# A change to a kernel

A Trainium2 kernel in raw Bass. Each change is traced through the code before it is run; then its result is given, and at the end why.

## The inputs

From the reference program:

~~~python
D_MODEL = 1024
BATCH = 1
SEQ = 256
DEPTH = 2
N_MIXERS = 2
N_HEADS = 8
HEAD_DIM = D_MODEL // N_HEADS
DIFF_HALF = HEAD_DIM // 2
MOBA_BLOCK = 256
MOBA_TOPK = 3
Q_BLOCK = 128
D_FF = -(-8 * D_MODEL // (3 * 256)) * 256
N_BUCKETS = 32
MAX_EXACT = N_BUCKETS // 2
MAX_DISTANCE = 2048
N_MOBA_LAYERS = (DEPTH + 1) // 2
N_DIFF_LAYERS = DEPTH // 2
RMS_EPS = 1e-6
NEG_INF = -1e30
DEPTH_2 = 1
D_MIX = D_MODEL
D_POOL = D_MIX // 2
D_LRU = D_MIX - D_POOL
POOL_WINDOWS = (2, 4, 8, 16)
N_POOL_GROUPS = len(POOL_WINDOWS)
POOL_GROUP_WIDTH = D_POOL // N_POOL_GROUPS
LRU_HEADS = 8
LRU_BLOCK = D_LRU // LRU_HEADS
CONV_WIDTH = 4
LRU_C = 8.0
D_FF_2 = 4 * D_MODEL
PLE_DIM = 256
D_IN_PROJ = D_POOL + D_LRU + D_LRU
_drawn_inputs = setup_inputs
def setup_inputs(seed=0):
    out = dict(first_inputs(seed))
    for name, value in second_inputs(seed + 1).items():
        if name != "x":
            out[name + "_2"] = value
    return out
def setup_inputs(seed=0):
    import zlib
    import numpy as np
    out = dict(_drawn_inputs(seed))
    spreads = {}
    factors = {'pool_b_2': 8.0,
     'pool_scale_2': 3.873,
     'conv_b_2': 8.0,
     'gate_a_b_2': 64.0,
     'gate_x_b_2': 64.0,
     'norm_ple_g_2': 36.693,
     'b_ple_gate_2': 200.0}
    for name, (base, spread) in spreads.items():
        noise = np.random.default_rng([zlib.crc32(name.encode()), seed]).standard_normal(out[name].shape)
        drawn = base * np.exp(spread * noise) if base else spread * noise
        out[name] = __import__('jax').numpy.asarray(drawn.astype(out[name].dtype))
    for name, factor in factors.items():
        out[name] = (out[name] * factor).astype(out[name].dtype)
    return out
~~~

## The kernel

This version passes the check below. Parts that the changes do not touch are left out, as marked.

~~~python
import math
from contextlib import ExitStack
import numpy as np
import concourse.bass as bass
from concourse import mybir
F32 = mybir.dt.float32
F32R = mybir.dt.float32r
BF16 = mybir.dt.bfloat16
ACT = mybir.ActivationFunctionType
ALU = mybir.AluOpType
AX_X = mybir.AxisListType.X
P = 128
D = 1024
KT = D // P
S = 256
ST = S // P
HALF_D = D // 2
DEPTH = 2
HEADS = 8
HD = D // HEADS
HALF = HD // 2
D_FF = -(-8 * D // (3 * 256)) * 256
# ... lines 23 to 28 left out
D_MIX_HALF = D // 2
# ... lines 30 to 34 left out
LRU_BLOCK = 64
D_FF_2 = 4 * D
# ... lines 37 to 40 left out
FRONT, BACK = slice(0, SLAB // 2), slice(SLAB // 2, SLAB)
# ... lines 42 to 51 left out
PLE_PROJ = MLP + 2 * UP_CHUNKS
PLE_GATE = PLE_PROJ + 1
N_SLABS = PLE_GATE + 4
# ... lines 55 to 58 left out
MISC = 3
FF_ACC = [4, 5, 6, 7]
OP_ACC = [[0, 1, 4, 7], [1, 2, 4, 7]]
FF_FIRST = [acc[0:2] for acc in OP_ACC]
FF_GATE = [2, 0]
FF_UP = [first[0] for first in FF_FIRST]
FF_FREE = [first[1] for first in FF_FIRST]
QK_TOKENS, QK_TURNED = [4, 5], [6, 7]
# ... lines 67 to 73 stand in the diff
BY_HALF = [(0, 0), (1, 0), (0, 1), (1, 1)]
Z_NEED = {0: (2, 4)}
T_BASE = [0, 2, 4, 6, 8, 12, 16]
ROW_C = 6 * DEPTH * KT
ROW_SUBLN = ROW_C + KT
ROWS_A = ROW_SUBLN + 1
R_NORM, R_MIX, R_MLP, R_PLE, R_CONV_W, R_CONV_B, R_GA_B, R_GX_B, R_L, R_POOL_B, R_POOL_S = (
# ... lines 81 to 85 left out
ADA = [(0, FIRST_TWO[m // 4], m % 4, (m + 1) % 3, m // 4) for m in range(8)]
ADA += [(0, G_A + c3, kp, c3, c3) for kp in range(4) for c3 in range(3)]
ADA += [(l, g, kp, j % 3, SLOT_COLS if l else SLOT_GF) for j, (l, g, kp) in enumerate(
    [(l, g, kp) for i, later in enumerate(FFN_MODS)
     for l, g, kp in [(1, later, kp) for kp in range(4)] + [(0, G_F, i)]] + [(0, G_F, 3)])]
ADA += [(1, g, kp, (kp + 1) % 2, slot) for g, slot in ((G_A, SLOT_GA), (SC_F, SLOT_COLS), (G_F, SLOT_GF)) for kp in range(4)]
FIRST_MODS = 8
TURN_CHUNKS = (3, 5, 8)
ADA_LATER, ADA_GA, ADA_SCF, ADA_GF = 20, 36, 40, 44
BY_TENSOR = ((5, 0), (5, 1), (7, 1))
def summed(m, k=0):
    return 2 * m + k - sum(block < (m, k) for block in BY_TENSOR)
def ada_turn(m):
# ... lines 99 to 104 stand in the diff
        self.first = first
    def __add__(self, k):
        return Slab(self.first + k)
    @property
    def raw_place(self):
        return self.first % RAW
    @property
# ... lines 112 to 117 left out
    def bank(self):
# ... lines 119 to 137 left out
def build(nc, x, c, rel_bias, ada_w, ada_b, norm_g, moba_w_qkv, moba_w_o, diff_w_qkv, diff_w_o, diff_lambda,
# ... lines 139 to 141 left out
    V, A, T, G = nc.vector, nc.scalar, nc.tensor, nc.gpsimd
# ... lines 143 to 145 left out
    with ExitStack() as ctx:
        def sb(name, shape, dt=F32):
            return ctx.enter_context(nc.sbuf_tensor(name, shape, dt))
        def sem(name):
            return ctx.enter_context(nc.semaphore(name))
# ... lines 151 to 153 left out
        ada_raw = sb("ada_raw", [P, ADA_RING - 1, 2, D])
        ada_sum = sb("ada_sum", [P, 3, D])
        xt = sb("xt", [P, ST, D])
        yg = sb("yg", [P, ST, D])
        grow = sb("grow", [P, D])
        h_hi = sb("h_hi", [P, KT, S], F32R)
        h_lo = sb("h_lo", [P, KT, S], F32R)
# ... lines 161 to 167 left out
        bias = sb("bias", [P, HEADS, S])
# ... lines 169 to 176 left out
        diag = sb("diag", [P, ST, P])
# ... lines 178 to 181 left out
        ssy = sb("ssy", [P, 4, ST, 2])
        vary = sb("vary", [P, 4, ST])
        rmsy = sb("rmsy", [P, 4, ST])
        rsy = sb("rsy", [P, 4, ST])
        ssx = sb("ssx", [P, 8, ST, 2])
        varx = sb("varx", [P, 8, ST])
        rmsx = sb("rmsx", [P, 8, ST])
        rsx = sb("rsx", [P, 8, ST])
        hss = sb("hss", [P, 4])
        hrms = sb("hrms", [P, 4])
        hrs = sb("hrs", [P, 4])
        maxes = sb("maxes", [P, 2, 4])
# ... lines 194 to 199 stand in the diff
        neg_lam = sb("neg_lam", [P, 1])
        subln = sb("subln", [P, 1])
        rel_rows = sb("rel_rows", [N_BUCKETS, HEADS])
        rel_t = sb("rel_t", [HEADS, N_BUCKETS])
        inv_t = sb("inv_t", [P, MAX_WINDOW])
        lruc = sb("lruc", [P, 8, CT])
        pool_bs = sb("pool_bs", [P, CT])
        line = silu_g[0:HEADS].rearrange("p a b -> p (a b)")[:, 0:LINE]
        junk = [t[:].rearrange("p a b -> p (a b)") for t in (silu_g, hid)]
        rowsA, rowsB = (hid[:].rearrange("p a b -> p (a b)")[:, n * P:(n + 1) * P] for n in range(2))
        def hidden_parts(chunk):
            at = slice(4 + 2 * (chunk - 1), 6 + 2 * (chunk - 1))
            return (hid_hi[:], hid_lo[:]) if chunk == 0 else (o_hi[:, at], o_lo[:, at])
        ada_hi, ada_lo = (o[:].rearrange("p a b -> p (a b)")[:, 0:D] for o in (o_hi, o_lo))
        def gate_split(b, c):
            if b % 2:
                return ada_hi[:, c * HALF_D:(c + 1) * HALF_D], ada_lo[:, c * HALF_D:(c + 1) * HALF_D]
# ... lines 217 to 219 left out
        def ada_place(p):
            return ada_raw[:, p] if p < 2 else yg[:]
# ... lines 222 to 228 left out
        mult = gate_r
        bias_flat = bias[:].rearrange("p a b -> p (a b)")
# ... lines 231 to 233 left out
        pool_d = grow[:].rearrange("p (t s) -> p t s", t=CT)
# ... lines 235 to 237 left out
        up = yg[:].rearrange("p a b -> p (a b)")[:, 0:CT * (PADW + S)].rearrange("p (t s) -> p t s", t=CT)
        proj = bias_flat[:, 0:ST * D].rearrange("p (t d) -> p t d", t=ST)
        out_tok = ada_raw[:, 0]
        brow = ada_raw[:, 1, 0]
        bias_row = yg[:, 0]
        ps = ctx.enter_context(nc.psum_tensor("ps", [P, 8, 512], F32))
        def half(c):
            return slice(c * HALF_D, (c + 1) * HALF_D)
        def tokens(t):
            return slice(t * P, (t + 1) * P)
        def turned_tile(t, c):
            return yg[:, t, half(c)].rearrange("p (f s) -> p f s", f=4)
        def h_part(h, t, c):
            return h[:, 4 * c:4 * c + 4, tokens(t)]
        slab_loaded = [sem(f"slab_loaded_{i}") for i in range(RAW)]
        slab_hi, slab_lo, slab_done = sem("slab_hi"), sem("slab_lo"), sem("slab_done")
        front_hi, front_lo = sem("front_hi"), sem("front_lo")
        first_mods = [sem(f"first_mods_{i}") for i in range(FIRST_MODS)]
        ada_loaded = [sem(f"ada_loaded_{i}") for i in range(ADA_RING)]
        ada_acc, ada_reduced, mod_ready, gain_ready = (
            sem(n) for n in ("ada_acc", "ada_reduced", "mod_ready", "gain_ready"))
        gate_hi_ready, gate_lo_ready = sem("gate_hi_ready"), sem("gate_lo_ready")
        ada_hi_ready, ada_lo_ready = sem("ada_hi_ready"), sem("ada_lo_ready")
        rows_loaded, x_loaded = sem("rows_loaded"), sem("x_loaded")
        rowsA_loaded = sem("rowsA_loaded")
        gate_rows_loaded, row_step, row_ready = sem("gate_rows_loaded"), sem("row_step"), sem("row_ready")
        final_row_loaded, brow_loaded = sem("final_row_loaded"), sem("brow_loaded")
        ident_step, const_ready, diag_zero = sem("ident_step"), sem("const_ready"), sem("diag_zero")
        tab_turned, tab_ready, c_ready = sem("tab_turned"), sem("tab_ready"), sem("c_ready")
        rel_turned, rel_ready, line_zero, line_ready, line_stored, bias_loaded = (
            sem(n) for n in ("rel_turned", "rel_ready", "line_zero", "line_ready", "line_stored", "bias_loaded"))
        acc_done = sem("acc_done")
        ysq_done, y_var, y_rms, y_rstd, y_gained = (
            sem(n) for n in ("ysq_done", "y_var", "y_rms", "y_rstd", "y_gained"))
        x_ready, xsq_done, x_var, x_rms, x_rstd = (
            sem(n) for n in ("x_ready", "xsq_done", "x_var", "x_rms", "x_rstd"))
        xs_ready, diag_ready, turned, t_ready, t_act_ready, hi_ready, h_ready = (
            sem(n) for n in ("xs_ready", "diag_ready", "turned", "t_ready", "t_act_ready", "hi_ready", "h_ready"))
        first_done, tok_ready, tok_turned = sem("first_done"), sem("tok_ready"), sem("tok_turned")
        direct_done = sem("direct_done")
        rstd_spread, rstd_ready = sem("rstd_spread"), sem("rstd_ready")
        lru_turned, lru_a, conv_first, scaled_bias = sem("lru_turned"), sem("lru_a"), sem("conv_first"), sem("scaled_bias")
        qkv_out, s_done, s_biased, s_max, s_negmax, s_exp, s_rsum, s_mixed, p_ready = (
            sem(n) for n in ("qkv_out", "s_done", "s_biased", "s_max", "s_negmax", "s_exp", "s_rsum",
                             "s_mixed", "p_ready"))
        pt_done, pt_ready, pv_done, o_hi_ready, o_ready = (
            sem(n) for n in ("pt_done", "pt_ready", "pv_done", "o_hi_ready", "o_ready"))
        head_sq, head_rms, head_rstd, head_scaled, head_turned = (
            sem(n) for n in ("head_sq", "head_rms", "head_rstd", "head_scaled", "head_turned"))
        silu_ready, hid_ready, hid_hi_ready, hid_lo_ready = (
            sem(n) for n in ("silu_ready", "hid_ready", "hid_hi_ready", "hid_lo_ready"))
        relu_ready = sem("relu_ready")
        lam_step, lam_exp = sem("lam_step"), sem("lam_exp")
        lruc_exp, lruc_step = sem("lruc_exp"), sem("lruc_step")
        mix_out, conv_step, gates_done, gates_out, lru_exp, lru_step, lru_mult, lru_scan = (
            sem(n) for n in ("mix_out", "conv_step", "gates_done", "gates_out", "lru_exp",
                             "lru_step", "lru_mult", "lru_scan"))
        pads_zero, pool_step, pool_done, pool_mm, pool_out, gelu_ready, lru_ready = (
            sem(n) for n in ("pads_zero", "pool_step", "pool_done", "pool_mm", "pool_out", "gelu_ready",
                             "lru_ready"))
        mix_hi, mix_ready = sem("mix_hi"), sem("mix_ready")
# ... lines 299 to 305 stand in the diff
        def first_mod_place(m):
            if 3 <= m < 6:
                return raw[:, m - 3].rearrange("p (k n) -> p k n", k=2)
            if m == 7:
                return bias[:].rearrange("p a b -> p (a b)").rearrange("p (k n) -> p k n", k=2)
            return ada_place(ADA[m][3])
        def wait_acc(engine, a, t, c, slab):
            if t == 1 and c == 1:
                engine.wait_ge(slab_done, slab + 1)
# ... lines 315 to 327 left out
        def on_all(v, at):
            return bass.AP(v.tensor, at, [[0, P], [1, D]])
        block = ctx.enter_context(nc.Block())
        @block.sync
        def _(sp):
            def load(n, src, parts):
                if n.first >= RAW:
                    sp.wait_ge(slab_lo, n.plus(1 - RAW))
                else:
                    if n.first + 3 == BY_TENSOR[0][0]:
                        sp.wait_ge(direct_done, 1)
                    else:
                        sp.wait_ge(ada_acc, summed(n.first + 4))
                sp.dma_start(parts(raw[:, n.raw_place]), src).then_inc(slab_loaded[n.raw_place], 16)
            def load_two(n, w, h, second):
                sp.wait_ge(slab_lo, n.plus(1 - RAW))
                for g in range(2):
                    src = w.rearrange("(h k p) n -> p h k n", p=P, k=4)[:, h, :, g * second:g * second + 256]
                    sp.dma_start(as_halves(raw[:, n.raw_place])[:, :, g * 256:(g + 1) * 256], src)                        .then_inc(slab_loaded[n.raw_place], 16)
            sp.dma_start(rowsA[0:ROW_C, :], ada_b.rearrange("l (t p) -> (l t) p", p=P)).then_inc(rowsA_loaded, 16)
            sp.dma_start(rowsA[ROW_C:ROW_C + KT, :], row_tiles(c[0])).then_inc(rowsA_loaded, 16)
            sp.dma_start(rowsA[ROW_SUBLN:ROWS_A, :], diff_subln_g).then_inc(rowsA_loaded, 16)
            sp.dma_start(rel_rows[:], rel_bias).then_inc(rel_loaded, 16)
            def first_mod(m):
                if m == 6:
                    sp.wait_ge(ada_acc, summed(1))
                sp.dma_start(first_mod_place(m), rows(ada_w[0][:, ds(ADA[m][1] * D, D)], ADA[m][2])).then_inc(first_mods[m], 16)
            first_mod(0)
            first_mod(1)
            sp.dma_start(xt[:], x[0].rearrange("(t p) d -> p t d", p=P)).then_inc(x_loaded, 16)
# ... lines 358 to 371 left out
            for r, n, src in vectors:
                sp.dma_start(rowsB[r:r + n, :], src).then_inc(rows_loaded, 16)
            first_mod(6)
            first_mod(7)
            for l in range(DEPTH):
                for j in range(PAIRS):
                    n = Slab(ATTN[l] + 3 * j)
                    for t in range(3):
                        if l and j == 0 and t < 2:
                            load_two(n + t, w_qkv[l], t, D)
                        else:
                            load(n + t, cols(w_qkv[l], j * 256 + t * D), as_cols)
# ... lines 384 to 393 left out
                if l == 0:
                    sp.dma_start(lam_in[:], bass.AP(diff_lambda.tensor, 0, [[0, P], [HALF, 4], [1, HALF]]))\
                        .then_inc(lam_loaded, 16)
            sp.wait_ge(diag_zero, 1)
            late = [(p_in, p_2[0, 0].rearrange("(t p) d -> p t d", p=P)),
                    (small_w[:, 2], pool_w_2[0].rearrange("g c d -> c g d"))]
            for g, w in enumerate((gate_a_w_2, gate_x_w_2)):
                for hh in range(2):
                    at = slice(hh * LRU_BLOCK, (hh + 1) * LRU_BLOCK)
                    late.append((small_w[at, g, :, at], w[0].rearrange("(t h) i j -> h i t j", h=2)[hh]))
            assert len(late) == N_LATE
            for dst, src in late:
                sp.dma_start(dst, src).then_inc(late_loaded, 16)
# ... lines 407 to 411 left out
            for s, col in enumerate((0, 256, 1024, 1280)):
# ... lines 413 to 416 left out
            for h in range(2):
                load(Slab(MLP + h), w[:, h, :, 0:HALF_D], as_halves)
# ... lines 419 to 422 left out
            load(Slab(MLP + 2 * UP_CHUNKS - 2), rows(w_down_2[0], UP_CHUNKS - 2), as_rows)
            sp.wait_ge(mix_ready, 2)
            sp.dma_start(grow[:], on_all(norm_final_g_2, 0)).then_inc(final_row_loaded, 16)
            sp.dma_start(brow, on_all(b_ple_gate_2, 0)).then_inc(brow_loaded, 16)
            load(Slab(MLP + 2 * UP_CHUNKS - 1), rows(w_down_2[0], UP_CHUNKS - 1), as_rows)
            load(Slab(PLE_PROJ), rows(w_ple_proj_2[0], 0), as_rows)
            gate_w = row_halves(w_ple_gate_2[0])
# ... lines 430 to 436 stand in the diff
        def _(pool):
            def load_ada(m):
                l, g, kp, place, _ = ADA[m]
                if m == FIRST_MODS:
                    pool.wait_ge(direct_done, 2)
                pool.wait_ge(ada_acc, summed(max(ada_last(m) + 1, min(m - 2, FIRST_MODS))))
                pool.dma_start(ada_place(place), rows(ada_w[l][:, ds(g * D, D)], kp)).then_inc(ada_loaded[place], 16)
            def load_gate_rows(b):
# ... lines 445 to 449 left out
                pool.dma_start(grow[:], on_all(norm_g, (4 * l + k) * D)).then_inc(gate_rows_loaded, 16)
                pool.dma_start(bias_row, on_all(ada_b, (6 * l + g) * D)).then_inc(gate_rows_loaded, 16)
# ... lines 452 to 466 left out
            pool.dma_start(bias[:], bass.AP(line_dram.tensor, 0, [[1, P], [LINE, HEADS], [1, S]])).then_inc(bias_loaded, 16)
# ... lines 468 to 470 left out
            for m in range(FIRST_MODS, len(ADA)):
                if m == FIRST_MODS + 2:
                    pool.wait_ge(h_ready, 4)
                elif m == ADA_LATER + 2:
                    pool.wait_ge(h_ready, 8)
                load_ada(m)
                for b, last in enumerate((ADA_LATER - 1, ADA_GA + 1, ADA_GA + 3, len(ADA) - 1)):
# ... lines 478 to 482 left out
        def _(pe):
            def three(out_ap, hi_s, lo_s, hi_m, lo_m, start, stop):
                T.matmul(out_ap, hi_s, hi_m, start=start, stop=False, skip_group_check=True)
                T.matmul(out_ap, hi_s, lo_m, start=False, stop=False, skip_group_check=True)
                return T.matmul(out_ap, lo_s, hi_m, start=False, stop=stop, skip_group_check=True)
            def col_slab(n, bank=None, meanwhile=None, z=None):
                pe.wait_ge(front_lo, n.plus(1))
                wh, wl = as_cols(w_hi[:, n.place]), as_cols(w_lo[:, n.place])
                bank = n.bank if bank is None else bank
                first = 0
                if z is not None:
                    first = 4
                    pe.wait_ge(hi_ready, 4 * z + Z_NEED[z][0])
                    for o in range(2):
                        to, cs = ps[:, bank, o * S:(o + 1) * S], slice(o * P, o * P + P)
# ... lines 498 to 502 left out
                    for o in range(2):
                        to, cs = ps[:, bank, o * S:(o + 1) * S], slice(o * P, o * P + P)
# ... lines 505 to 507 left out
                for k in range(first, KT):
                    if k == KT // 2:
                        pe.wait_ge(slab_lo, n.plus(1))
                    for o in range(2):
                        cs = slice(o * P, o * P + P)
# ... lines 513 to 516 left out
                last.then_inc(slab_done, 1)
            def first_two(n, z, banks, turn_second):
                for t in range(ST):
                    for s in range(2):
                        if t == 0:
                            pe.wait_ge(front_lo, n.plus(s + 1))
                        wh, wl = as_halves(w_hi[:, (n + s).place]), as_halves(w_lo[:, (n + s).place])
# ... lines 524 to 544 left out
                        if t == 1:
                            last.then_inc(slab_done, 1)
                    if t == 0:
                        last.then_inc(first_done, 1)
            def v_slab(n, meanwhile=None):
                pe.wait_ge(front_lo, n.plus(1))
                wh, wl = as_cols(w_hi[:, n.place]), as_cols(w_lo[:, n.place])
# ... lines 552 to 559 left out
                last.then_inc(slab_done, 1)
            def row_part(n, banks, parts, t, c, first, stop):
                hi, lo = parts
                wh, wl = as_rows(w_hi[:, n.place]), as_rows(w_lo[:, n.place])
# ... lines 564 to 569 left out
            def row_slab(n, banks, parts, first, meanwhile=None):
# ... lines 571 to 575 left out
                last.then_inc(slab_done, 1)
# ... lines 577 to 579 left out
            def row_last_two(n, banks, parts, parts_next, wait_next, meanwhile=None, at=None):
                for t in range(ST):
                    for c in range(2):
                        last = row_part(n, banks, parts, t, c, False, False)
                        if t == 1 and c == 1:
                            last.then_inc(slab_done, 1)
# ... lines 586 to 595 left out
                last.then_inc(slab_done, 1)
# ... lines 597 to 651 left out
            def direct(bank, m, ks, first):
                pe.wait_ge(first_mods[m], 16)
                for k in ks:
                    at = 2 * ADA[m][2] + k
# ... lines 656 to 680 left out
            for l in range(DEPTH):
# ... lines 682 to 777 left out
                def reduce_tile(t):
                    ts, to = slice(t * P, (t + 1) * P), ps[:, MISC, 2 * t:2 * t + 2]
# ... lines 780 to 831 left out
            for t in range(ST):
                last = T.matmul(ps[:, RSTD_BANK, tokens(t)], ones[:], diag[:, t], start=True, stop=True)
# ... lines 834 to 864 left out
            for chunk in range(2, UP_CHUNKS):
                n = Slab(MLP + 2 * chunk - 2)
                if chunk == UP_CHUNKS - 3:
                    for o in range(2):
                        for t in range(ST):
# ... lines 870 to 878 left out
            pe.wait_ge(hid_lo_ready, H0 + UP_CHUNKS - 1)
            row_last_two(n, FF_ACC, hidden_parts((UP_CHUNKS - 2) % 3), hidden_parts((UP_CHUNKS - 1) % 3),
                         lambda: pe.wait_ge(hid_lo_ready, H0 + UP_CHUNKS))
            pe.wait_ge(p_lo_ready, 1)
            n = Slab(PLE_PROJ)
            for t, c in BY_TILE:
                last = row_part(n, PROJ_BANKS, (o_hi[:, 0:2], o_lo[:, 0:2]), t, c, True, True)
# ... lines 886 to 914 stand in the diff
                if n.first >= N_SLABS:
                    return
                act.wait_ge(slab_loaded[n.raw_place], 16 * n.loads)
                if n.first >= RING:
                    act.wait_ge(slab_done, n.plus(1 - RING))
                A.activation(w_hi[:, n.place, FRONT], raw[:, n.raw_place, FRONT], ACT.Copy).then_inc(front_hi, 1)
                A.activation(w_hi[:, n.place, BACK], raw[:, n.raw_place, BACK], ACT.Copy).then_inc(slab_hi, 1)
            def y_square(b, a, banks, slab, t, c):
# ... lines 923 to 925 left out
                A.activation(junk[c], ps[:, banks[2 * t + c]], ACT.Square, accum_out=ssy[:, b, t, c:c + 1])\
                    .then_inc(ysq_done, 1)
            def y_root(b, t):
                act.wait_ge(y_var, 2 * b + t + 1)
                act.wait_ge(ysq_done, 4 * b + 2 * t + 2)
                A.activation(rmsy[:, b, t:t + 1], ssy[:, b, t, 1:2], ACT.Sqrt, bias=vary[:, b, t:t + 1],
                             scale=1.0 / D).then_inc(y_rms, 1)
            def x_square(z, t, c):
                if z:
                    act.wait_ge(x_ready, 4 * (z - 1) + 2 * t + c + 1)
                if 4 * z + 2 * t + c > 1:
                    act.wait_ge(xsq_done, 4 * z + 2 * t + c - 1)
                if z:
                    left, of = junk[c], xt[:, t, half(c)]
                else:
                    left, of = h_part(h_lo, t, c), xt[:, t, half(c)].rearrange("p (f s) -> p f s", f=4)
                A.activation(left, of, ACT.Square, accum_out=ssx[:, z, t, c:c + 1]).then_inc(xsq_done, 1)
            def x_root(z, t):
                act.wait_ge(x_var, 2 * z + t + 1)
                act.wait_ge(xsq_done, 4 * z + 2 * t + 2)
                A.activation(rmsx[:, z, t:t + 1], ssx[:, z, t, 1:2], ACT.Sqrt, bias=varx[:, z, t:t + 1],
                             scale=1.0 / D).then_inc(x_rms, 1)
            def hi_part(z, unit, t, c):
                act.wait_ge(t_ready, T_BASE[z] + (unit if z > 3 else unit // 2) + 1)
                A.activation(h_part(h_hi, t, c), turned_tile(t, c), ACT.Copy).then_inc(hi_ready, 1)
            def t_modulated(z, unit, t, c, gains, shift):
                act.wait_ge(turned, 4 * z + unit + 1)
                for f in range(4):
                    k = 4 * c + f
                    last = A.activation(turned_tile(t, c)[:, f], ps[:, TURN[z][2 * t + c], f * P:(f + 1) * P],
                                        ACT.Identity, bias=mods[:, shift, k:k + 1], scale=gains[:, k:k + 1])
                last.then_inc(t_act_ready, 1)
            def own_hi_part(count, t, c):
                act.wait_ge(t_act_ready, count)
                A.activation(h_part(h_hi, t, c), turned_tile(t, c), ACT.Copy).then_inc(hi_ready, 1)
            def gate_hi(b):
# ... lines 962 to 964 left out
                elif b == 3:
                    act.wait_ge(slab_done, OPROJ[1] + KT // 2)
                for c in range(2):
                    A.activation(gate_split(b, c)[0], ada_sum[:, ADA[GATE_PART[b]][4], half(c)], ACT.Copy)\
# ... lines 969 to 991 left out
            def tokens_out(n, banks, t):
                if t == 0:
                    act.wait_ge(first_done, 2)
                else:
                    act.wait_ge(slab_done, n.plus(2))
                A.activation(junk[t], ps[:, banks[t]], ACT.Copy).then_inc(tok_ready, 1)
# ... lines 998 to 1018 left out
            for l in range(DEPTH):
                units = 1 + l
                def exps(pairs):
                    act.wait_ge(s_negmax, pairs)
                    for u in range(2 * units):
                        A.activation(prob[:, u, 0:S], prob[:, u, 0:S], ACT.Exp, bias=maxes[:, 0, u:u + 1],
                                     accum_out=sums[:, 0, u:u + 1])
                        last = A.activation(prob[:, u, S:S + P], prob[:, u, S:S + P], ACT.Exp,
                                            bias=maxes[:, 1, u:u + 1], accum_out=sums[:, 1, u:u + 1])
# ... lines 1028 to 1034 left out
                def heads_out(pairs, j, at):
                    act.wait_ge(pv_done, pairs)
                    if l == 0:
                        A.activation(o_hi[:, at], ps[:, MISC], ACT.Copy).then_inc(o_hi_ready, 1)
                    else:
                        for u in range(4):
                            last = A.activation(junk[0][:, u * P:(u + 1) * P], ps[:, MISC, u * P:(u + 1) * P], ACT.Square,
                                                accum_out=hss[:, u:u + 1])
# ... lines 1043 to 1046 left out
                def heads_hi(j, at):
                    act.wait_ge(head_turned, j)
                    A.activation(o_hi[:, at], ps[:, MISC], ACT.Copy, scale=subln[:, 0:1]).then_inc(o_hi_ready, 1)
                def queries_out(banked):
                    A.activation(qkv[:, 0].rearrange("p h (t s) -> p (h t) s", t=ST),
                                 banked.rearrange("p (u s) -> p u s", u=2 * ST)[:, :, ::-1], ACT.Copy,
                                 scale=(HALF if l else HD) ** -0.5).then_inc(qkv_out, 1)
                def values_out(n):
                    act.wait_ge(slab_done, n.plus(1))
                    A.activation(qkv[:, 2], ps[:, n.bank], ACT.Copy).then_inc(qkv_out, 1)
                def pair(j, n, first):
# ... lines 1058 to 1060 left out
                    if l and first:
# ... lines 1062 to 1067 left out
                        A.activation(qkv[:, 1], ps[:, QK_TURNED[1]], ACT.Copy).then_inc(qkv_out, 1)
# ... lines 1069 to 1074 left out
                    act.wait_ge(slab_done, n.plus(1))
# ... lines 1076 to 1121 left out
                def hidden_hi(chunk, parts):
                    act.wait_ge(hid_ready, chunk)
                    A.activation(hidden_parts(parts)[0], hid[:], ACT.Copy).then_inc(hid_hi_ready, 1)
# ... lines 1125 to 1132 left out
                for chunk in range(1, FF_CHUNKS):
# ... lines 1134 to 1139 left out
                    if l == 0 and chunk in TURN_CHUNKS:
# ... lines 1141 to 1143 left out
                        A.activation(ada_hi, ada_sum[:, SLOT_COLS], ACT.Copy).then_inc(ada_hi_ready, 1)
# ... lines 1145 to 1172 left out
            act.wait_ge(x_var, 9)
            A.activation(rmsx[:, 4], varx[:, 4], ACT.Sqrt, bias=eps[:, 0:1], scale=1.0 / D).then_inc(x_rms, 1)
            act.wait_ge(x_rstd, 9)
            for t in range(ST):
                if t == 0:
                    act.wait_ge(first_done, 4)
                else:
                    act.wait_ge(slab_done, n.plus(2))
                A.activation(junk[t], ps[:, LRU_TOKENS[t]], ACT.Copy, scale=rsx[:, 4, t:t + 1]).then_inc(tok_ready, 1)
# ... lines 1182 to 1184 left out
            for g in range(2):
                A.activation(ul[:, 2 * g:2 * g + 2, PADC:PADC + S], ps[:, LRU_TURNED[g]].rearrange("p (o s) -> p o s", o=2),
                             ACT.Copy).then_inc(lru_turned, 1)
            act.wait_ge(lru_turned, 2)
            for t in range(CT):
                A.activation(xb[:, t], ul[:, t, 0:S], ACT.Identity, bias=tabB[:, R_CONV_B + t:R_CONV_B + t + 1],
                             scale=tabB[:, R_CONV_W + t:R_CONV_W + t + 1]).then_inc(conv_first, 1)
# ... lines 1192 to 1210 left out
            A.activation(mult[:], a_t[:], ACT.Square).then_inc(lru_exp, 1)
            act.wait_ge(pool_mm, 1)
            act.wait_ge(scaled_bias, 1)
            for t in range(CT):
                last = A.activation(pool_d[:, t], ps[:, 4 + t // 2, (t % 2) * S:(t % 2) * S + S], ACT.Identity,
                                    bias=pool_bs[:, t:t + 1], scale=tabB[:, R_POOL_S + t:R_POOL_S + t + 1])
            last.then_inc(pool_out, 1)
            act.wait_ge(pool_out, 1)
            A.activation(o_hi[:, 0:CT], pool_d[:], ACT.Copy).then_inc(mix_hi, 1)
# ... lines 1220 to 1222 left out
            A.activation(mult[:], th[:], ACT.Sqrt, scale=-1.0).then_inc(lru_mult, 1)
# ... lines 1224 to 1230 left out
            A.activation(o_hi[:, CT:2 * CT], lru_h[:], ACT.Copy).then_inc(mix_hi, 1)
# ... lines 1232 to 1243 left out
            def squared(chunk, parts):
                act.wait_ge(relu_ready, chunk - H0)
                act.wait_ge(hid_lo_ready, chunk - 1)
                A.activation(hid[:], silu_g[:], ACT.Square).then_inc(hid_ready, 1)
                act.wait_ge(hid_ready, chunk)
                A.activation(hidden_parts(parts)[0], hid[:], ACT.Copy).then_inc(hid_hi_ready, 1)
            for t in range(ST):
                act.wait_ge(relu_ready, t + 1)
                A.activation(junk[t], yg[:, 0, half(t)], ACT.Square).then_inc(hid_ready, 1)
            split_hi(Slab(MLP + 3))
            act.wait_ge(tok_turned, 5)
            for chunk in range(2):
                A.activation(hidden_parts(chunk)[0], ps[:, UP_TURNED[chunk]].rearrange("p (o s) -> p o s", o=2), ACT.Copy)\
# ... lines 1257 to 1265 left out
            A.activation(o_hi[:, 0:2], ps[:, MISC], ACT.Copy).then_inc(p_hi_ready, 1)
            A.preload_act_table(ACT.Sqrt)
            x_square(6, 0, 0)
            x_square(6, 0, 1)
            n = Slab(PLE_GATE)
# ... lines 1271 to 1273 left out
            def projection_out(t, c):
                wait_acc(act, 6, t, c, PLE_PROJ)
                A.activation(proj[:, t, half(c)], ps[:, PROJ_BANKS[2 * t + c]], ACT.Copy).then_inc(proj_out, 1)
# ... lines 1277 to 1279 left out
            hi_part(6, 1, 0, 1)
            hi_part(6, 2, 1, 0)
            hi_part(6, 3, 1, 1)
            act.wait_ge(x_var, 12)
            A.activation(rmsx[:, 6], varx[:, 6], ACT.Sqrt, bias=eps[:, 0:1], scale=1.0 / D).then_inc(x_rms, 1)
            split_hi(n + 2)
            projection_out(1, 0)
# ... lines 1287 to 1306 stand in the diff
                if n.first >= N_SLABS:
                    return
                dve.wait_ge(front_hi, n.plus(1))
                V.tensor_tensor(w_lo[:, n.place, FRONT], raw[:, n.raw_place, FRONT],
                                w_hi[:, n.place, FRONT].bitcast(F32), ALU.subtract).then_inc(front_lo, 1)
            def back(n):
                if n.first >= N_SLABS:
# ... lines 1314 to 1317 left out
            def split_lo(n):
                front(n)
                back(n)
            def ada(m):
# ... lines 1322 to 1328 left out
                for k in range(2):
# ... lines 1330 to 1334 left out
                    else:
                        dve.wait_ge(ada_acc, summed(m, k))
                        V.scalar_tensor_tensor(out=ada_sum[:, slot], in0=buffer[:, k], scalar=scalar,
                                               in1=ada_sum[:, slot], op0=ALU.mult, op1=ALU.add)\
                            .then_inc(ada_acc, 1)
            def gate_lo(b):
                for c in range(2):
                    hi, lo = gate_split(b, c)
                    dve.wait_ge(gate_hi_ready, 2 * b + c + 1)
                    V.tensor_tensor(lo, ada_sum[:, ADA[GATE_PART[b]][4], half(c)], hi.bitcast(F32), ALU.subtract)\
                        .then_inc(gate_lo_ready, 1)
            def mod(g, sums):
                V.tensor_tensor(mods[:, g], sums, tabA[:, g * KT:(g + 1) * KT], ALU.add).then_inc(mod_ready, 1)
            def gain_of(i, mods_done):
# ... lines 1349 to 1351 left out
                V.scalar_tensor_tensor(out=gain[:, i], in0=mods[:, g], scalar=1.0, in1=tabB[:, row:row + KT],
                                       op0=ALU.add, op1=ALU.mult).then_inc(gain_ready, 1)
            def gate_row(b, banks, sums):
                dve.wait_ge(gate_rows_loaded, 32 * (b + 1))
                dve.wait_ge(ada_reduced, sums)
                for c in range(2):
                    V.tensor_tensor(bias_row[:, half(c)], bias_row[:, half(c)], ps[:, banks[c]], ALU.add)\
                        .then_inc(row_step, 1)
                dve.wait_ge(row_step, 2 * b + 2)
                V.tensor_tensor(grow[:], grow[:], bias_row, ALU.mult).then_inc(row_ready, 1)
# ... lines 1362 to 1371 left out
            def y_inverse(b, t):
                dve.wait_ge(y_rms, 2 * b + t + 1)
                V.reciprocal(rsy[:, b, t:t + 1], rmsy[:, b, t:t + 1]).then_inc(y_rstd, 1)
            def x_update(b, t):
                dve.wait_ge(y_rstd, 2 * b + t + 1)
                dve.wait_ge(y_gained, 4 * b + 2 * t + 2)
                for c in range(2):
                    V.scalar_tensor_tensor(out=xt[:, t, half(c)], in0=yg[:, t, half(c)], scalar=rsy[:, b, t:t + 1],
                                           in1=xt[:, t, half(c)], op0=ALU.mult, op1=ALU.add).then_inc(x_ready, 1)
            def x_inverse(z, t):
                dve.wait_ge(xsq_done, 4 * z + 2 * t + 1)
                V.tensor_scalar(varx[:, z, t:t + 1], ssx[:, z, t, 0:1], 1.0 / D, EPS, ALU.mult, ALU.add)\
                    .then_inc(x_var, 1)
                dve.wait_ge(x_rms, 2 * z + t + 1)
                V.reciprocal(rsx[:, z, t:t + 1], rmsx[:, z, t:t + 1]).then_inc(x_rstd, 1)
                dve.wait_ge(x_rstd, 2 * z + t + 1)
# ... lines 1388 to 1431 left out
            def bank(n):
# ... lines 1433 to 1730 left out
            V.tensor_tensor(varx[:, 4], ssx[:, 4, :, 0], ssx[:, 4, :, 1], ALU.add).then_inc(x_var, 1)
            dve.wait_ge(x_rms, 9)
            V.reciprocal(rsx[:, 4], rmsx[:, 4]).then_inc(x_rstd, 1)
            dve.wait_ge(x_rstd, 9)
            for t in range(ST):
                V.tensor_scalar(diag[:, t], ident[:], rsx[:, 4, t:t + 1], None, ALU.mult).then_inc(diag_ready, 1)
            split_lo(n + 3)
            rstd_pair = rstd[:].rearrange("p (o s) -> p o s", o=1).to_broadcast([P, 2, S])
            def branch(s, dst):
                dve.wait_ge(slab_done, MIX_IN + s + 1)
                V.tensor_tensor(dst, bank(n + s), rstd_pair, ALU.mult).then_inc(mix_out, 1)
            def conv(t0, steps):
                for k in range(1, CONV):
                    for t in (t0, t0 + 1):
# ... lines 1745 to 1747 left out
                        V.scalar_tensor_tensor(out=xb[:, t], in0=ul[:, t, k:k + S], scalar=w, in1=xb[:, t], op0=ALU.mult,
                                               op1=ALU.add).then_inc(conv_step, 1)
# ... lines 1750 to 1763 left out
            for g in range(len(POOL_WINDOWS)):
                dst, lag = win[g % 2], 1 << g
                V.tensor_tensor(dst[:, g:CT, PADW:], src[:, g:CT, PADW:], src[:, g:CT, PADW - lag:PADW - lag + S],
                                ALU.add).then_inc(pool_step, 1)
# ... lines 1768 to 1813 left out
            def x_added(a, banks, slab, t):
                for c in range(2):
                    wait_acc(dve, a, t, c, slab)
                    V.tensor_tensor(xt[:, t, half(c)], xt[:, t, half(c)], ps[:, banks[2 * t + c]], ALU.add)\
                        .then_inc(x_ready, 1)
# ... lines 1819 to 1829 left out
            dve.wait_ge(xsq_done, 4 * 6)
            V.tensor_tensor(varx[:, 5], ssx[:, 5, :, 0], ssx[:, 5, :, 1], ALU.add).then_inc(x_var, 1)
            H0 = DEPTH * FF_CHUNKS
            def rectified(n, chunk):
                dve.wait_ge(slab_done, n.plus(1))
                dve.wait_ge(hid_ready, chunk - 1)
                dve.wait_ge(tok_turned, 5)
                V.tensor_scalar(silu_g[:], bank(n), 0.0, None, ALU.max).then_inc(relu_ready, 1)
# ... lines 1838 to 1841 left out
            dve.wait_ge(x_var, 10)
            V.tensor_scalar(varx[:, 5], varx[:, 5], 1.0 / D, EPS, ALU.mult, ALU.add).then_inc(x_var, 1)
            for t in range(ST):
                if t == 0:
                    dve.wait_ge(first_done, 5)
                else:
                    dve.wait_ge(slab_done, MLP + 2)
                V.tensor_scalar(yg[:, 0, half(t)], ps[:, UP_TOKENS[t]], 0.0, None, ALU.max).then_inc(relu_ready, 1)
            split_lo(Slab(MLP + 3))
            dve.wait_ge(x_var, 11)
            V.reciprocal(rsx[:, 5], varx[:, 5]).then_inc(x_rstd, 1)
# ... lines 1853 to 1868 left out
            dve.wait_ge(x_rstd, 10)
            def x_scaled(t):
                for c in range(2):
                    wait_acc(dve, 5, t, c, MLP + 2 * UP_CHUNKS - 1)
                    V.scalar_tensor_tensor(out=xt[:, t, half(c)], in0=ps[:, FF_ACC[2 * t + c]],
                                           scalar=rsx[:, 5, t:t + 1], in1=xt[:, t, half(c)], op0=ALU.mult,
                                           op1=ALU.add).then_inc(x_ready, 1)
            n = Slab(PLE_GATE)
# ... lines 1877 to 1885 left out
            t_plain(6, 3, 1, 1, R_PLE)
            lo_part(6, 3, 1, 1)
            dve.wait_ge(xsq_done, 4 * 7)
            V.tensor_tensor(varx[:, 6], ssx[:, 6, :, 0], ssx[:, 6, :, 1], ALU.add).then_inc(x_var, 1)
            split_lo(n + 2)
            dve.wait_ge(x_rms, 10)
            V.reciprocal(rsx[:, 6], rmsx[:, 6]).then_inc(x_rstd, 1)
# ... lines 1893 to 1924 stand in the diff
        'gate_x_b_2', 'lru_L_2', 'w_out_2', 'norm_mlp_g_2', 'w_up_2', 'w_down_2', 'norm_ple_g_2',
        'w_ple_gate_2', 'b_ple_gate_2', 'w_ple_proj_2', 'norm_final_g_2']
def kernel(**inputs):
    import concourse.bacc as bacc
    from concourse.bass_utils import run_bass_kernel_spmd
    nc = bacc.Bacc("TRN2", target_bir_lowering=False, num_devices=1)
    arrays, args = {}, []
# ... lines 1932 to 1935 left out
    args.append(nc.dram_tensor("out_x", (1, S, D), F32, kind="ExternalOutput").ap())
    build(nc, *args)
    return run_bass_kernel_spmd(nc, [arrays], core_ids=[0]).results[0]["out_x"]
~~~

## The check

Each version is built for the chip and then run in the instruction-level simulator with its race detector on. The run must end, and the outputs must be finite and agree with the reference within bounds. A version can fail by a data race, a semaphore race, a deadlock, NaN or inf, wrong values, a read of memory that it has not written, or a refusal by the build. The simulator fills memory that was never written with NaN and refuses most reads of bytes that still belong to an earlier tile.

## Change 1, to the kernel above

~~~diff
--- before.py
+++ after.py
@@ -67,7 +67,6 @@
 LRU_TOKENS, LRU_TURNED, RSTD_BANK = [2, 3], [4, 5], 6
 UP_TOKENS, UP_TURNED = [0, 3], [1, 0]
 PROJ_BANKS = [0, 1, 2, 3]
-GATE_BANKS = [0, 1, 2, 3]
 TURN = [[4, 5, 6, 7], [2, 3, 5, 6], [0, 1, 2, 3], [0, 3, 5, 6], [0, 1, 4, 5], [1, 2, 4, 5], [4, 5, 6, 7]]
 WARM = {1: 1, 2: 4, 3: 2}
 BY_TILE = [(0, 0), (0, 1), (1, 0), (1, 1)]
@@ -99,6 +98,7 @@
     return sum(ADA[i][3] == ADA[m][3] for i in range(FIRST_MODS, m + 1))
 def ada_last(m):
     return max(i for i in range(m) if ADA[i][3] == ADA[m][3])
+LAST = [(0, 0, 512, 0), (1, 0, 512, 1), (0, 512, 1024, 2), (1, 512, 768, 3), (1, 768, 1024, 4)]
 TWO_LOADS = [first + h for first in (FFN[0], ATTN[1], FFN[1]) for h in range(2)]
 class Slab:
     def __init__(self, first):
@@ -194,6 +194,7 @@
         sums = sb("sums", [P, 2, 4])
         rsums = sb("rsums", [P, 2, 4])
         eps = sb("eps", [P, 1])
+        ss_last = sb("ss_last", [P, 1])
         lam_in = sb("lam_in", [P, 4, HALF])
         lam_prod = sb("lam_prod", [P, 2, HALF])
         lam_s = sb("lam_s", [P, 4])
@@ -299,7 +300,8 @@
         p_turned, p_hi_ready, p_lo_ready = (sem(n) for n in ("p_turned", "p_hi_ready", "p_lo_ready"))
         proj_out, gate_done, gate_scaled, gate_out, gate_mixed = (
             sem(n) for n in ("proj_out", "gate_done", "gate_scaled", "gate_out", "gate_mixed"))
-        out_ready, stored = sem("out_ready"), sem("stored")
+        out_ready, out_act_ready, stored = sem("out_ready"), sem("out_act_ready"), sem("stored")
+        out_gained = sem("out_gained")
         lru_in, inv_ready, rel_loaded, late_loaded = (
             sem(n) for n in ("lru_in", "inv_ready", "rel_loaded", "late_loaded"))
         lam_loaded = sem("lam_loaded")
@@ -430,7 +432,10 @@
             for j in range(4):
                 load(Slab(PLE_GATE + j), gate_w[:, j % 2, :, half(j // 2)], as_halves)
             for n, (t, hc) in enumerate(BY_TILE):
-                sp.wait_ge(out_ready, n + 1)
+                if (t, hc) == (1, 0):
+                    sp.wait_ge(out_act_ready, 1)
+                else:
+                    sp.wait_ge(out_ready, (1, 2, 0, 3)[n])
                 sp.dma_start(out[0, t * P:(t + 1) * P, half(hc)], out_tok[:, t, half(hc)]).then_inc(stored, 16)
             sp.wait_ge(stored, 16 * 4)
         @block.gpsimd
@@ -886,29 +891,33 @@
                 last.then_inc(slab_done if (t, c) == (1, 1) else acc_done, 1)
             turn_raw(6, 0)
             turn_raw(6, 1)
-            def gate_part(n, j, t):
+            def gate_part(n, j, piece):
+                t, a, b, bank = piece
+                cs, to = slice(a % HALF_D, a % HALF_D + b - a), ps[:, bank, 0:b - a]
                 wh, wl = as_halves(w_hi[:, n.place]), as_halves(w_lo[:, n.place])
                 for k in range(4):
                     if t == 0 and k % 2 == 0:
                         pe.wait_ge((front_lo, slab_lo)[k // 2], n.plus(1))
                     kk = 4 * (j % 2) + k
-                    last = three(ps[:, GATE_BANKS[2 * (j // 2) + t]], h_hi[:, kk, tokens(t)], h_lo[:, kk, tokens(t)],
-                                 wh[:, k], wl[:, k], kk == 0, kk == KT - 1)
+                    last = three(to, h_hi[:, kk, tokens(t)], h_lo[:, kk, tokens(t)],
+                                 wh[:, k, cs], wl[:, k, cs], kk == 0, kk == KT - 1)
                 return last
             n = Slab(PLE_GATE)
             pe.wait_ge(proj_out, 2)
             pe.wait_ge(h_ready, 4 * 6 + 1)
-            gate_part(n, 0, 0)
+            gate_part(n, 0, LAST[0])
             pe.wait_ge(h_ready, 4 * 6 + 3)
-            gate_part(n, 0, 1).then_inc(slab_done, 1)
+            gate_part(n, 0, LAST[1]).then_inc(slab_done, 1)
             pe.wait_ge(h_ready, 4 * 6 + 4)
-            gate_part(n + 1, 1, 0).then_inc(gate_done, 1)
-            gate_part(n + 1, 1, 1).then_inc(slab_done, 1)
+            gate_part(n + 1, 1, LAST[0]).then_inc(gate_done, 1)
+            gate_part(n + 1, 1, LAST[1]).then_inc(slab_done, 1)
             pe.wait_ge(proj_out, 4)
-            gate_part(n + 2, 2, 0)
-            gate_part(n + 3, 3, 0).then_inc(gate_done, 1)
-            gate_part(n + 2, 2, 1).then_inc(slab_done, 1)
-            gate_part(n + 3, 3, 1).then_inc(slab_done, 1)
+            gate_part(n + 2, 2, LAST[2])
+            gate_part(n + 3, 3, LAST[2]).then_inc(gate_done, 1)
+            gate_part(n + 2, 2, LAST[3])
+            gate_part(n + 3, 3, LAST[3]).then_inc(gate_done, 1)
+            gate_part(n + 2, 2, LAST[4]).then_inc(slab_done, 1)
+            gate_part(n + 3, 3, LAST[4]).then_inc(slab_done, 1)
         @block.scalar
         def _(act):
             def split_hi(n):
@@ -1287,20 +1296,25 @@
             projection_out(1, 1)
             A.preload_act_table(ACT.Sigmoid)
             split_hi(n + 3)
-            for j, (t, c) in enumerate(BY_HALF):
+            for j, (t, a, b, bank) in enumerate(LAST):
                 act.wait_ge(gate_scaled, j + 1)
-                A.activation(yg[:, t, half(c)], yg[:, t, half(c)], ACT.Sigmoid).then_inc(gate_out, 1)
-                if j == 3:
+                A.activation(yg[:, t, a:b], yg[:, t, a:b], ACT.Sigmoid).then_inc(gate_out, 1)
+                if j == len(LAST) - 1:
                     A.preload_act_table(ACT.Sqrt)
+                    act.wait_ge(x_var, 13)
+                    A.activation(rmsx[:, 7, 0:1], ssx[:, 7, 0, 1:2], ACT.Sqrt, bias=varx[:, 7, 0:1], scale=1.0 / D)\
+                        .then_inc(x_rms, 1)
                 act.wait_ge(x_ready, 4 * 6 + j + 1)
                 act.wait_ge(xsq_done, 4 * 7 + j - 1)
-                A.activation(junk[j % 2], xt[:, t, half(c)], ACT.Square, accum_out=ssx[:, 7, t, c:c + 1])\
-                    .then_inc(xsq_done, 1)
-            act.wait_ge(x_var, 13)
-            for t in range(ST):
-                act.wait_ge(xsq_done, 4 * 7 + 3 + t)
-                A.activation(rmsx[:, 7, t:t + 1], ssx[:, 7, t, 1:2], ACT.Sqrt, bias=varx[:, 7, t:t + 1],
-                             scale=1.0 / D).then_inc(x_rms, 1)
+                sums_to = ss_last[:] if j == len(LAST) - 1 else ssx[:, 7, t, a // HALF_D:a // HALF_D + 1]
+                A.activation(junk[j % 2][:, 0:b - a], xt[:, t, a:b], ACT.Square, accum_out=sums_to).then_inc(xsq_done, 1)
+            act.wait_ge(x_var, 14)
+            act.wait_ge(xsq_done, 4 * 7 + len(LAST))
+            A.activation(rmsx[:, 7, 1:2], ss_last[:], ACT.Sqrt, bias=varx[:, 7, 1:2], scale=1.0 / D).then_inc(x_rms, 1)
+            act.wait_ge(out_gained, 3)
+            act.wait_ge(x_rstd, 13)
+            A.activation(out_tok[:, 1, 0:HALF_D], out_tok[:, 1, 0:HALF_D], ACT.Copy, scale=rsx[:, 7, 1:2])\
+                .then_inc(out_act_ready, 1)
         @block.vector
         def _(dve):
             def front(n):
@@ -1893,32 +1907,48 @@
             split_lo(n + 3)
             dve.wait_ge(x_rstd, 11)
             dve.wait_ge(brow_loaded, 16)
-            for j, (t, c) in enumerate(BY_HALF):
+            dve.wait_ge(final_row_loaded, 16)
+            for j, (t, a, b, bank) in enumerate(LAST):
                 if t == 0:
-                    dve.wait_ge(gate_done, c + 1)
+                    dve.wait_ge(gate_done, 1 + a // HALF_D)
+                elif j == 3:
+                    dve.wait_ge(gate_done, 3)
                 else:
-                    dve.wait_ge(slab_done, PLE_GATE + 2 * c + 2)
-                V.scalar_tensor_tensor(out=yg[:, t, half(c)], in0=ps[:, GATE_BANKS[2 * c + t]],
-                                       scalar=rsx[:, 6, t:t + 1], in1=brow[:, half(c)], op0=ALU.mult, op1=ALU.add)\
+                    dve.wait_ge(slab_done, PLE_GATE + (2 if a == 0 else 4))
+                V.scalar_tensor_tensor(out=yg[:, t, a:b], in0=ps[:, bank, 0:b - a],
+                                       scalar=rsx[:, 6, t:t + 1], in1=brow[:, a:b], op0=ALU.mult, op1=ALU.add)\
                     .then_inc(gate_scaled, 1)
                 dve.wait_ge(gate_out, j + 1)
-                V.tensor_tensor(proj[:, t, half(c)], yg[:, t, half(c)], proj[:, t, half(c)], ALU.mult)\
-                    .then_inc(gate_mixed, 1)
+                V.tensor_tensor(proj[:, t, a:b], yg[:, t, a:b], proj[:, t, a:b], ALU.mult).then_inc(gate_mixed, 1)
                 dve.wait_ge(gate_mixed, j + 1)
-                V.tensor_tensor(xt[:, t, half(c)], xt[:, t, half(c)], proj[:, t, half(c)], ALU.add)\
-                    .then_inc(x_ready, 1)
+                V.tensor_tensor(xt[:, t, a:b], xt[:, t, a:b], proj[:, t, a:b], ALU.add).then_inc(x_ready, 1)
+                if j == len(LAST) - 1:
+                    break
+                dve.wait_ge(x_ready, 4 * 6 + j + 1)
+                V.tensor_tensor(out_tok[:, t, a:b], xt[:, t, a:b], grow[:, a:b], ALU.mult).then_inc(out_gained, 1)
                 if j == 1:
                     dve.wait_ge(xsq_done, 4 * 7 + 2)
                     V.tensor_scalar(varx[:, 7], ssx[:, 7, :, 0], 1.0 / D, EPS, ALU.mult, ALU.add).then_inc(x_var, 1)
-            dve.wait_ge(final_row_loaded, 16)
-            for t in range(ST):
-                dve.wait_ge(x_rms, 11 + t)
-                V.reciprocal(rsx[:, 7, t:t + 1], rmsx[:, 7, t:t + 1]).then_inc(x_rstd, 1)
-                dve.wait_ge(x_rstd, 12 + t)
-                for c in range(2):
-                    V.scalar_tensor_tensor(out=out_tok[:, t, half(c)], in0=xt[:, t, half(c)],
-                                           scalar=rsx[:, 7, t:t + 1], in1=grow[:, half(c)], op0=ALU.mult,
-                                           op1=ALU.mult).then_inc(out_ready, 1)
+                elif j == 3:
+                    dve.wait_ge(x_var, 13)
+                    dve.wait_ge(xsq_done, 4 * 7 + 4)
+                    V.scalar_tensor_tensor(out=varx[:, 7, 1:2], in0=ssx[:, 7, 1, 1:2], scalar=1.0 / D,
+                                           in1=varx[:, 7, 1:2], op0=ALU.mult, op1=ALU.add).then_inc(x_var, 1)
+            dve.wait_ge(x_rms, 11)
+            V.reciprocal(rsx[:, 7, 0:1], rmsx[:, 7, 0:1]).then_inc(x_rstd, 1)
+            dve.wait_ge(x_rstd, 12)
+            dve.wait_ge(out_gained, 4)
+            for c in range(2):
+                V.tensor_scalar(out_tok[:, 0, half(c)], out_tok[:, 0, half(c)], rsx[:, 7, 0:1], None, ALU.mult)\
+                    .then_inc(out_ready, 1)
+            dve.wait_ge(x_rms, 12)
+            V.reciprocal(rsx[:, 7, 1:2], rmsx[:, 7, 1:2]).then_inc(x_rstd, 1)
+            dve.wait_ge(x_rstd, 13)
+            a, b = LAST[-1][1:3]
+            V.scalar_tensor_tensor(out=out_tok[:, 1, a:b], in0=xt[:, 1, a:b], scalar=rsx[:, 7, 1:2], in1=grow[:, a:b],
+                                   op0=ALU.mult, op1=ALU.mult)
+            a, b = LAST[-2][1:3]
+            V.tensor_scalar(out_tok[:, 1, a:b], out_tok[:, 1, a:b], rsx[:, 7, 1:2], None, ALU.mult).then_inc(out_ready, 1)
 _INS = ['x', 'c', 'rel_bias', 'ada_w', 'ada_b', 'norm_g', 'moba_w_qkv', 'moba_w_o', 'diff_w_qkv', 'diff_w_o',
         'diff_lambda', 'diff_subln_g', 'ffn_w_in', 'ffn_w_out', 'p_2', 'norm_mix_g_2', 'w_in_2', 'pool_w_2',
         'pool_b_2', 'pool_scale_2', 'conv_w_2', 'conv_b_2', 'gate_a_w_2', 'gate_a_b_2', 'gate_x_w_2',
~~~

### Trace

1. Hunks in order.
   - `GATE_BANKS` goes. `LAST` arrives with five pieces (t, a, b, bank): (0,0,512,0), (1,0,512,1), (0,512,1024,2), (1,512,768,3), (1,768,1024,4).
   - New SBUF `ss_last` [P,1]; new semaphores `out_act_ready`, `out_gained`.
   - SP: the four stores wait on `out_ready` 1, 2, then `out_act_ready` 1, then `out_ready` 3.
   - PE: `gate_part` takes a piece; token tile 1's second half is split over banks 3 and 4; `gate_done` now reaches 3.
   - ACT: sigmoid and square per piece; the last sum goes to `ss_last`; roots are taken one at a time; one in-place scaling of `out_tok[:, 1, 0:512]`.
   - DVE: five pieces, early `out_tok = xt * grow`, a second `varx` step, separate final scalings.

2. PE slices. `cs` is 0:512 for a=0 and a=512, 0:256 for a=512,b=768, and 256:512 for a=768. `as_halves` gives 512 columns per k, so all fit. Outputs `ps[:, bank, 0:b-a]` are 512 or 256 fp32, within one bank. For j=2, kk runs 0..3 with start at kk=0; for j=3, kk runs 4..7 and stops at 7. Every group starts alone in its own bank, so the clearing of written-bits over a whole bank, as the Trainium skill's PSUM page describes, touches no other open group.

3. Are the banks free? Banks 0 and 1 follow `pe.wait_ge(proj_out, 2)`, banks 2 and 3 follow `proj_out` 4. Bank 4 is new here. Its last user is `TURN[6][0]` = 4, the transposed unit 0 of z=6, which is evacuated before that unit's `h_part` is finished. PE has passed `h_ready, 4 * 6 + 4` = 28 before the first write to bank 4. The older `FF_ACC` reads of bank 4 feed xt, which precedes that transpose. DVE reading bank 3 while PE writes bank 4 involves different banks. No collision.

4. PE weight waits. Pieces 3 and 4 have t=1 and skip `front_lo`/`slab_lo`. `LAST[2]` has t=0 and already waited for both halves of n+2 and n+3, earlier on the same queue. `gate_done` is 1 (`LAST[0]`), 2 (`LAST[2]`), 3 (`LAST[3]`); `slab_done` gets PLE_GATE+1..+4 in the same number as before. No slab beyond PLE_GATE+3 exists to reuse places.

5. DVE waits by trip. j=0: gate_done 1. j=1: slab_done PLE_GATE+2. j=2: gate_done 2. j=3: gate_done 3. j=4: slab_done PLE_GATE+4. Each names exactly the second-half accumulation of its piece.

6. ACT trips. Square j raises `xsq_done` to 29+j. The wait is 27+j: j=4 waits 31, so square 2, the earlier user of `junk[0]`, is complete; j=3 waits 30, so square 1 of `junk[1]` is. The width is 0:b-a, equal to the input's.

7. Is the early root at j=4 ordered after square 2? It reads `ssx[:, 7, 0, 1:2]`, written by square 2 (`xsq_done` 31), yet ACT's own last wait on that semaphore was 30, in trip 3. A same-engine read after write needs more. ACT did wait `gate_scaled` 5 first. DVE issues the fifth `gate_scaled` only after `dve.wait_ge(xsq_done, 4 * 7 + 4)` = 32 at j=3. So squares 0 to 3 are complete; this closes through DVE. Its bias `varx[:, 7, 0:1]` is covered by `x_var` 13.

8. Variance of tile 1. At j=1, after xsq_done 30, both `ssx[:, 7, :, 0]` are complete and `x_var` becomes 13. At j=3, after `x_var` 13 and xsq_done 32, `ssx[:, 7, 1, 1:2]` holds columns 512:768 and its mean part is added, `x_var` 14. The final root adds `ss_last / D`, covering 768:1024. Total: each column once, EPS once. `ss_last` is written by the fifth square and read after `xsq_done` 33.

9. Does anything wait in a circle? ACT trip 4: `gate_out` 5 is issued before the wait for `x_var` 13, which DVE supplied at j=1. DVE then mixes and raises `x_ready` to 29; ACT squares. DVE waits `x_rms` 11 (given in trip 4), then 12, which needs `x_var` 14 and 33, both supplied. ACT's final copy waits `x_rstd` 13, from DVE after `x_rms` 12. No cycle.

10. Early use of `grow` and `out_tok`. `final_row_loaded` is now waited before the loop; SP loads it after `mix_ready` 2, before the gate weights. `out_tok` is `ada_raw[:, 0]`; `brow` is `ada_raw[:, 1, 0]`, so distinct. Other aliases in lines 222-237 are partly left out; the printed users at this stage (`proj` in bias, yg, xt) do not overlap. Each gain multiply waits `x_ready` 25+j, so the same-engine read of xt is fenced.

11. Final scalings. Tile 0: `x_rstd` 12 and `out_gained` 4, so both in-place inputs are complete. ACT reads `out_tok[:, 1, 0:512]`, the second gained piece; `out_gained` 3 covers it, and `x_rstd` 13 covers the scale. DVE's last `scalar_tensor_tensor` reads `xt[:, 1, 768:1024]`, written in trip 4, without its own `x_ready` 29 wait. `x_rms` 12 follows `xsq_done` 33, whose square waited `x_ready` 29. Closed. The `tensor_scalar` on 512:768 reads piece 3, covered by `out_gained` 4.

12. Store of (1,1). It waits `out_ready` 3, raised only by the `tensor_scalar`; the preceding `scalar_tensor_tensor` on 768:1024 has no increment. Can the DMA see that piece unfinished? The PSUM page of the Trainium skill states that the VectorE queue is strict FIFO, and increments fire on instruction completion. Its warning about unsafe pairs concerns sequencer nops and a following instruction's reads. Here the increment sits on a later datapath instruction of the same engine, so it arrives after the earlier write under in-order completion. That page does not say completion order in so many words for VectorE. The printed ACT loops (`last.then_inc(t_act_ready, 1)`) rest on the same order for their engine. This is a small remaining risk.

13. Store of (1,0) waits `out_act_ready` 1, raised once by ACT. (0,0) and (0,1) wait 1 and 2. The tuple's 0 is never used.

14. Names and legality. `bank` as a loop name in the DVE block rebinds the function `bank`, after its last printed use. The printed ACT code uses `n.bank`, an attribute. `ACT.Copy` with a [P,1] scale appears elsewhere on `rsx[:, 4]`. DVE instructions take at most one PSUM tensor input. `ss_last` holds four bytes per partition.

15. Weighing: counts, banks, sums and coverage all agree. The riskiest new accesses are the early root (closed by `gate_scaled` 5 behind `xsq_done` 32) and the unsignalled last multiply, resting on VectorE's in-order queue. The forecast is that the version passes.

Verdict before the run: it passes the check (chance of passing: 88 in 100).

### Result

The version passed the check. It also gave the right result on a Trainium2 chip.

## Why change 1 passed

A near version failed with a data race:

~~~text
PsumBankConflict: PSUM bank conflict (core 0): DVE READ(ps) and the earlier PE WRITE(ps) both use PSUM bank 3, partitions 0-31, and nothing orders them: the earlier instruction is PE instruction #5901 and engine DVE is only synchronized with PE instructions through #5877.
Prior Instruction I-6986 :  PE Matmult out=[dt.float32@ps_set+1792:[[4096, 128], [1, 256]]] in=[dt.float32r@w_hi_set+1792:[[8192, 128], [1, 256]], dt.float32r@h_lo_set+1920:[[2048, 128], [1, 128]]] start_tensor_calc=False stop_tensor_calc=True tile_size=(128, 128) tile_position=(0, 0)  update:S[slab_done]++1
[cut]
~~~

From that version to this one (the hunks that bear on the fault; 4 others are left out):

~~~diff
--- before.py
+++ after.py
@@ -100,5 +99,5 @@
 def ada_last(m):
     return max(i for i in range(m) if ADA[i][3] == ADA[m][3])
-LAST = [(0, 0, 512), (1, 0, 512), (0, 512, 1024), (1, 512, 768), (1, 768, 1024)]
+LAST = [(0, 0, 512, 0), (1, 0, 512, 1), (0, 512, 1024, 2), (1, 512, 768, 3), (1, 768, 1024, 4)]
 TWO_LOADS = [first + h for first in (FFN[0], ATTN[1], FFN[1]) for h in range(2)]
 class Slab:
@@ -893,5 +892,7 @@
             turn_raw(6, 0)
             turn_raw(6, 1)
-            def gate_part(n, j, t, cs=slice(0, HALF_D)):
+            def gate_part(n, j, piece):
+                t, a, b, bank = piece
+                cs, to = slice(a % HALF_D, a % HALF_D + b - a), ps[:, bank, 0:b - a]
                 wh, wl = as_halves(w_hi[:, n.place]), as_halves(w_lo[:, n.place])
                 for k in range(4):
@@ -899,24 +900,23 @@
                         pe.wait_ge((front_lo, slab_lo)[k // 2], n.plus(1))
                     kk = 4 * (j % 2) + k
-                    last = three(ps[:, GATE_BANKS[2 * (j // 2) + t], cs], h_hi[:, kk, tokens(t)], h_lo[:, kk, tokens(t)],
-                                 wh[:, k, cs], wl[:, k, cs], kk == 0 and cs.start == 0, kk == KT - 1)
+                    last = three(to, h_hi[:, kk, tokens(t)], h_lo[:, kk, tokens(t)],
+                                 wh[:, k, cs], wl[:, k, cs], kk == 0, kk == KT - 1)
                 return last
             n = Slab(PLE_GATE)
             pe.wait_ge(proj_out, 2)
             pe.wait_ge(h_ready, 4 * 6 + 1)
-            gate_part(n, 0, 0)
+            gate_part(n, 0, LAST[0])
             pe.wait_ge(h_ready, 4 * 6 + 3)
-            gate_part(n, 0, 1).then_inc(slab_done, 1)
+            gate_part(n, 0, LAST[1]).then_inc(slab_done, 1)
             pe.wait_ge(h_ready, 4 * 6 + 4)
-            gate_part(n + 1, 1, 0).then_inc(gate_done, 1)
-            gate_part(n + 1, 1, 1).then_inc(slab_done, 1)
+            gate_part(n + 1, 1, LAST[0]).then_inc(gate_done, 1)
+            gate_part(n + 1, 1, LAST[1]).then_inc(slab_done, 1)
             pe.wait_ge(proj_out, 4)
-            gate_part(n + 2, 2, 0)
-            gate_part(n + 3, 3, 0).then_inc(gate_done, 1)
-            front, back = slice(0, 256), slice(256, HALF_D)
-            gate_part(n + 2, 2, 1, front)
-            gate_part(n + 3, 3, 1, front).then_inc(gate_done, 1)
-            gate_part(n + 2, 2, 1, back).then_inc(slab_done, 1)
-            gate_part(n + 3, 3, 1, back).then_inc(slab_done, 1)
+            gate_part(n + 2, 2, LAST[2])
+            gate_part(n + 3, 3, LAST[2]).then_inc(gate_done, 1)
+            gate_part(n + 2, 2, LAST[3])
+            gate_part(n + 3, 3, LAST[3]).then_inc(gate_done, 1)
+            gate_part(n + 2, 2, LAST[4]).then_inc(slab_done, 1)
+            gate_part(n + 3, 3, LAST[4]).then_inc(slab_done, 1)
         @block.scalar
         def _(act):
@@ -1916,6 +1916,5 @@
                 else:
                     dve.wait_ge(slab_done, PLE_GATE + (2 if a == 0 else 4))
-                at = a % HALF_D
-                V.scalar_tensor_tensor(out=yg[:, t, a:b], in0=ps[:, GATE_BANKS[2 * (a // HALF_D) + t], at:at + b - a],
+                V.scalar_tensor_tensor(out=yg[:, t, a:b], in0=ps[:, bank, 0:b - a],
                                        scalar=rsx[:, 6, t:t + 1], in1=brow[:, a:b], op0=ALU.mult, op1=ALU.add)\
                     .then_inc(gate_scaled, 1)
~~~

The easiest place to break is token tile 1's second half. DVE scales columns 512:768 after `dve.wait_ge(gate_done, 3)`, while PE may still be accumulating columns 768:1024. `LAST` gives these pieces banks 3 and 4, and both PE (`ps[:, bank, 0:b - a]`) and DVE (`in0=ps[:, bank, 0:b - a]`) use that field, so the overlap never shares a bank.

The near version put both quarters in `GATE_BANKS[3]`, bank 3, at `cs` front and back. Its message names a PE write at `ps_set+1792`, which is 3*512+256: the back quarter. That write is #5901, while DVE was synchronized only through #5877. The gap of 24 equals the two back `gate_part` calls, each 4 trips of three matmuls, after the increment to `gate_done` 3. The DVE side is likely the front quarter's scaling read.

The columns were disjoint. The message counts a conflict per bank, and the Trainium skill's PSUM page states that engines must be kept apart by bank and quadrant, not by address.

Bank 4 is free by then: its printed use for z=6 is `TURN[6][0]`, and PE has passed `h_ready` 28. With its own bank, each quarter starts with `kk == 0`.

The trace in hindsight. The forecast was right. Step 3 decided it: "DVE reading bank 3 while PE writes bank 4 involves different banks", with steps 2 and 5 giving the pieces and waits. Step 15 ranked two other accesses as riskier. Step 3's claim that the transposed unit in bank 4 is evacuated rests on left-out lines of the z=6 transpose and of the `h_ready` increments; step 10's aliases are also partly left out. The simulator accepted step 12's unsignalled last multiply, and the one chip run gave right values, but neither proves a completion order there on every chip run. The early root in step 7 recounts correctly: `gate_scaled` 5 lies behind `xsq_done` 32.

To carry over. When a matmul output is split so that one part is read while the next is still accumulating, check that the parts lie in different PSUM banks (or at least different quadrants), not merely in different columns, and that the newly used bank's earlier reader is finished.
